# A change to a kernel

A Trainium2 kernel in raw Bass. Each change is traced through the code before it is run; then its result is given, and at the end why.

## The inputs

From the reference program:

~~~python
D_MODEL = 1024
BATCH = 1
SEQ = 1024
DEPTH = 1
HEAD_DIM = 64
N_ATT_HEADS = 6
N_KV_GROUPS = 2
ATT_WIDTH = N_ATT_HEADS * HEAD_DIM
KV_WIDTH = N_KV_GROUPS * HEAD_DIM
N_IDX_HEADS = 8
IDX_DIM = 32
TOPK_MAX = 256
Q_BLOCK = 128
CONV_CHANNELS = 384
SHORT_CONV_K = 3
N_CROSS_HEADS = 4
CROSS_WIDTH = N_CROSS_HEADS * HEAD_DIM
MEM_LEN = 256
N_BRANCHES = 3
D_FF = 2816
FFN_CONV_K = 3
ROPE_THETA = 500000.0
ROPE_FRACTION = 4
NORM_EPS = 1e-6
PROJ_SIZES = (ATT_WIDTH, KV_WIDTH, KV_WIDTH, N_IDX_HEADS * IDX_DIM, IDX_DIM, N_IDX_HEADS,
              3 * CONV_CHANNELS, CROSS_WIDTH, N_BRANCHES * D_MODEL)
PROJ_WIDTH = sum(PROJ_SIZES)
N_MIXERS = 2
N_MEM = 256
MEM_HEADS = 4
MEM_HD = 64
SB_HEADS = 12
SB_HD = 64
SB_BLOCK = 128
HG_HEADS = 6
HG_DK = 128
HG_DV = 128
HG_CHUNK = 64
D_FF_2 = 4 * D_MODEL
D_MIX = SB_HEADS * SB_HD + MEM_HEADS * MEM_HD
SB_PROJ = 3 * SB_HEADS * SB_HD + MEM_HEADS * MEM_HD
N_LAYERS_A = (DEPTH + N_MIXERS - 1) // N_MIXERS
LN_EPS = 1e-5
def setup_inputs(seed=0):
    out = dict(first_inputs(seed))
    for name, value in second_inputs(seed + 1).items():
        if name != "x":
            out[name + "_2"] = value
    return out
def setup_inputs(seed=0):
    import zlib
    import numpy as np
    out = dict(_drawn_inputs(seed))
    spreads = {}
    factors = {'b_gate': 8.0, 'g_mem': 8.0, 'g_ffn': 4.074, 'g_final': 2.702, 'ln_ffn_b_2': 2.782}
    for name, (base, spread) in spreads.items():
        noise = np.random.default_rng([zlib.crc32(name.encode()), seed]).standard_normal(out[name].shape)
        drawn = base * np.exp(spread * noise) if base else spread * noise
        out[name] = __import__('jax').numpy.asarray(drawn.astype(out[name].dtype))
    for name, factor in factors.items():
        out[name] = (out[name] * factor).astype(out[name].dtype)
    return out
~~~

## The kernel

This version passes the check below. Parts that the changes do not touch are left out, as marked.

~~~python
from contextlib import ExitStack
import numpy as np
import concourse.bass as bass
from concourse import mybir
F32 = mybir.dt.float32
F32R = mybir.dt.float32r
ACT = mybir.ActivationFunctionType
ALU = mybir.AluOpType
AX = mybir.AxisListType
P = 128
S = 1024
D = 1024
KB = D // P
TB = S // P
MEM = 256
HD = 64
ATT_H, GROUPS = 6, 2
IDX_H, IDX_D = 8, 32
TOPK = 256
# ... lines 20 to 26 left out
SCALE = HD ** -0.5
IDX_SCALE = (IDX_H * IDX_D) ** -0.5
NEG = -1e30
TAKEN = -3e38
BIG_E = 2.0 ** 60
RAW = 2
# ... lines 33 to 39 left out
T_GATE = 23
T_ATT = T_GATE + 4 * KB
# ... lines 42 to 71 left out
IDX_STEPS = (TB - TOPK // P) * IDX_H
DSA_PLAN = [(i, g) for i in range(TB) for g in range(GROUPS)]
DSA_STEPS = len(DSA_PLAN)
# ... lines 75 to 92 stand in the diff
HEAD_STEPS = 12
PAIR_STEPS = 2 * HEAD_STEPS
STICK_STEPS = SB_H * HEAD_STEPS
# ... lines 96 to 119 left out
def cols(h):
    return slice(0, S) if h is None else slice(512 * h, 512 * h + 512)
# ... lines 122 to 133 left out
def score_at(i):
    return P * (i * (i + 1) // 2)
# ... lines 136 to 139 left out
def build(nc, io, out):
    with ExitStack() as ctx:
        base = (nc.sbuf_base + 31) // 32 * 32
        def at(name, shape, dtype, kib):
            return nc.alloc_sbuf_tensor_at(name, shape, dtype, offset=base + int(kib * 1024))
        def sem(name):
            return ctx.enter_context(nc.semaphore(name))
# ... lines 147 to 154 left out
        mats = {name: at(name, [P, P], F32, 104 + 0.5 * n) for n, name in enumerate(MATRICES)}
        ident, ones = mats["ident"], mats["ones"]
# ... lines 157 to 160 left out
        Y0 = 112
        k_f = at("k_f", [P, S], F32, Y0)
        q_f = at("q_f", [P, 3, S], F32, Y0 + 4)
        v_f = at("v_f", [P, TB, P], F32, Y0 + 16)
        score = at("score", [P, score_at(TB)], F32, Y0 + 20)
# ... lines 166 to 181 left out
        qi_hi, qi_lo = (at(n, [P, 2, IDX_S], F32R, 88 + 6 * m) for m, n in enumerate(("qi_hi", "qi_lo")))
        ki_hi, ki_lo = (at(n, [P, S], F32R, Y0 + 98 + 4 * m) for m, n in enumerate(("ki_hi", "ki_lo")))
        stack_in = at("stack_in", [P, 4 * STACK], F32, Y0 + 36)
        stack_mats = at("stack_mats", [P, 4, STACK], F32R, Y0 + 106)
        ki_stack = at("ki_stack", [P, S], F32R, Y0 + 46)
        qi_stack = at("qi_stack", [P, IDX_H, IDX_S], F32R, Y0 + 50)
        yc_hi = at("yc_hi", [P, 3, S], F32R, Y0 + 74)
# ... lines 189 to 201 stand in the diff
        qc2_f = at("qc2_f", [P, 2, S], F32, Y0 + 38)
        y2_f = at("y2_f", [P, KB, S], F32, Y0 + 38)
        qs_hi, qs_lo, ks = (at(n, [P, 3, S], F32R, Y0 + 12 * m) for m, n in enumerate(("qs_hi", "qs_lo", "ks")))
# ... lines 205 to 207 left out
        sv = at("sv", [P, 3, TB, P], F32R, Y0 + 88)
        sv_t = at("sv_t", [P, S], F32, Y0 + 100)
        out_low = at("out_low", [HD, 2, 512], F32, Y0 + 104)
        stay = [at(f"stay{n}", [P, 512], F32, kib) for n, kib in enumerate((96, 98, 100, 102, 107, Y0 + 36, Y0 + 108))]
        wt_hi, wt_lo = (at(n, [P, 2, 512], F32R, 88 + 4 * m) for m, n in enumerate(("wt_hi", "wt_lo")))
        def par(name, k=0):
# ... lines 214 to 219 stand in the diff
        taps_act, taps_dve = tiny[:, 96:96 + 6 * FG], tiny[:, 128:128 + 6 * FG]
        wi_f = tiny[:, 160:160 + TB * IDX_H].rearrange("p (i h) -> p i h", h=IDX_H)
        dense = ctx.enter_context(nc.psum_tensor("dense", [P, 2, S], F32))
        side = ctx.enter_context(nc.psum_tensor("side", [P, 2, S], F32))
        weights_loaded = [sem(f"weights_loaded{r}") for r in range(RAW)]
        weights_rounded, weights_split = sem("weights_rounded"), sem("weights_split")
        tile_done, first_done = sem("tile_done"), sem("first_of_two_done")
# ... lines 227 to 240 left out
        parts = {n: (sem(n + "_rounded"), sem(n + "_split")) for n in (
            "h", "mem", "ym", "yc", "ya", "merged", "h2", "hidden", "x2", "mem2", "y2", "x3", "hidden2")}
# ... lines 243 to 245 left out
                                                       sem("index_stack_copied"))
        idx_ready, rel_ready, rel_used = sem("index_products"), sem("relu_ready"), sem("relu_used")
        mturned = sem("mem_values_turned")
# ... lines 249 to 260 stand in the diff
        att_sums, att_free, merged_sum = sem("att_out_ready"), pair("att_out_free"), sem("merged_ready")
        tap_ready, taps_done, acted = sem("first_tap_ready"), sem("taps_done"), sem("hidden_gate_ready")
        product_ready, squared = sem("hidden_product_ready"), sem("hidden_squared")
# ... lines 264 to 273 left out
        spill_gate = nc.dram_tensor("spill_gate", [KB, P, S], F32).ap()
        spill_x = nc.dram_tensor("spill_x", [P, KB, S], F32).ap()
        spill_part = nc.dram_tensor("spill_part", [KB, P, S], F32).ap()
        block = ctx.enter_context(nc.Block())
        def att_turn_bank(x):
            return dense[:, 0, 512 * (x % 2):512 * (x % 2) + REP * P]
        def att_out_bank(s):
# ... lines 281 to 288 stand in the diff
            return side[:, 0, 512 * (m % 2) + c0:512 * (m % 2) + 512]
        def z_bank(n):
            return side[:, 1, 512 * (n % 2):512 * (n % 2) + chunk(n)[5]]
        def project_bank(p, c, half):
            return dense[:, 1 if p == 0 and c == 1 else 0, 512 * half:512 * half + 512]
# ... lines 294 to 301 left out
        def emptied(eng, u, i=0, per=0):
            eng.wait_ge(sums_free[u % 2], i * (per // 2) + (u // 2 + 1))
# ... lines 304 to 307 left out
        def out_evicted(eng, norm, u, k, h):
            if h == 0:
                eng.wait_ge(half_evicted, halves_before(norm, k) + 1)
            else:
                emptied(eng, u + k)
        def meet(eng, me, count):
            count[0] += 1
            eng.drain().then_inc(met[me], 1)
            for other in met:
                if other != me:
                    eng.wait_ge(met[other], count[0])
        @block.sync
        def _(sp):
            sp.dma_start(small[:, :], io["small"]).then_inc(consts_in, 16)
            for name in MATRICES[:2]:
                sp.dma_start(mats[name][:, :], io[name]).then_inc(consts_in, 16)
# ... lines 324 to 329 left out
            for name in MATRICES[2:]:
                sp.dma_start(mats[name][:, :], io[name]).then_inc(tables_in, 16)
            sp.dma_start(rope_tab[:, :, :], io["rope_tab"]).then_inc(tables_in, 16)
            sp.dma_start(stack_in[:, :], io["stack_mats"]).then_inc(tables_in, 16)
            with sp.Fori(1, TILES // RAW) as i:
                for r in range(RAW):
                    sp.wait_ge(weights_split, i * RAW + (r - RAW + 1))
                    sp.dma_start(raw[:, r, :], io["w_stream"][bass.ds(i * RAW + r, 1)].rearrange("a p k -> p (a k)")
                                 ).then_inc(weights_loaded[r], 16)
            for r in range(TILES % RAW):
                t = TILES // RAW * RAW + r
                sp.wait_ge(weights_split, t - RAW + 1)
# ... lines 342 to 344 left out
        def _(pool):
            def split(t, r, loads):
                pool.wait_ge(weights_loaded[r], loads)
                pool.tensor_tensor(w_hi[:, r % 2, :], raw[:, r, :], zero[:, 0:1].broadcast_to([P, D]), ALU.add).then_inc(weights_rounded, 1)
                pool.wait_ge(weights_rounded, t + 1)
                pool.tensor_tensor(w_lo[:, r % 2, :], raw[:, r, :], w_hi[:, r % 2, :].bitcast(F32), ALU.subtract
                                   ).then_inc(weights_split, 1)
            pool.memset(zero[:, :], 0.0)
            pool.drain()
# ... lines 354 to 369 left out
            def split_part(t, part):
# ... lines 371 to 374 left out
                if part < 2:
                    done = pool.tensor_tensor(w_hi[:, t % 2, half], raw[:, t % RAW, half],
                                              zero[:, 0:1].broadcast_to([P, 512]), ALU.add)
                    if part == 1:
                        done.then_inc(weights_rounded, 1)
# ... lines 380 to 382 left out
                done = pool.tensor_tensor(w_lo[:, t % 2, half], raw[:, t % RAW, half], w_hi[:, t % 2, half].bitcast(F32),
# ... lines 384 to 410 left out
        def _(pe):
            met_n = [0]
# ... lines 413 to 429 left out
            def tile(t, u, hi=a_hi, lo=a_lo, blocks=KB, width=S, at_block=0, ready=None, i=0, per=(0, 0),
                     done=tile_done):
                s = u % 2
                if u >= 2:
                    pe.wait_ge(sums_free[s], i * (per[1] // 2) + u // 2)
                pe.wait_ge(weights_split, i * per[0] + (t + 1))
                product(t % 2, halves(dense, s, width), hi, lo, blocks, at_block, ready).then_inc(done, 1)
# ... lines 437 to 452 left out
            def half_product(t, o, hi, lo, h, begin, end, blocks, at_block=0):
                for b in range(begin, end):
                    w = slice(P * (at_block + b), P * (at_block + b) + P)
                    pe.matmul(o, w_hi[:, t % 2, w], hi[:, b, cols(h)], start=b == 0, stop=False)
                    pe.matmul(o, w_hi[:, t % 2, w], lo[:, b, cols(h)], start=False, stop=False)
                    last = pe.matmul(o, w_lo[:, t % 2, w], hi[:, b, cols(h)], start=False, stop=b == blocks - 1)
                return last
# ... lines 460 to 565 left out
            for n in range(IDX_H + 1):
                width, head = (S, 0) if n == 0 else (IDX_S, n - 1)
                hi, lo = (ki_hi, ki_lo) if n == 0 else (qi_hi[:, head // 4, :], qi_lo[:, head // 4, :])
# ... lines 569 to 579 left out
            def memory_block(t, b):
                if b == 0:
                    pe.wait_ge(sums_free[t % 2], t // 2)
                    pe.wait_ge(weights_split, t + 1)
# ... lines 584 to 642 left out
            def gate_blocks(i):
                for j in range(2):
                    for c in range(4):
# ... lines 646 to 648 left out
                        else:
                            if isinstance(i, int) and j == 0:
                                pe.wait_ge(parts["yc"][1], 3)
                                pe.wait_ge(parts["ym"][1], 2)
                            tile(t, t, hi=yc_hi, lo=yc_lo, blocks=3, i=i, per=(8, 8), done=first_done)
                            if not isinstance(i, int):
# ... lines 655 to 688 stand in the diff
                att_logits(n)
            for x in range(len(DSA_TURNS) + DSA_LAG):
                if x < len(DSA_TURNS):
                    att_turn(x)
                for n in LOGITS_AT.get(x, ()):
# ... lines 694 to 704 stand in the diff
            for n in range(KB):
                if n == 0:
                    two_tiles(T_WO, T_WO, parts["merged"][1], range(KB))
# ... lines 708 to 710 left out
            def feed(t0, u0, ups, hidden, blocks, per, begin, n0, halve=False):
                def group(i):
# ... lines 713 to 719 left out
                    pe.wait_ge(weights_split, i * per[0] + (t + 1))
                    for m in range(2):
                        u = u0 + ups + m
                        pe.wait_ge(sums_free[u % 2], i * (per[1] // 2) + u // 2)
                        if m == 0:
                            pe.wait_ge(hidden, i * blocks + (n0 + blocks - 1))
                        product(t % 2, halves(dense, u % 2), b_hi, b_lo, blocks - 1, m * blocks, end=False)
                    pe.wait_ge(hidden, i * blocks + (n0 + blocks))
                    for m in range(2):
                        product(t % 2, halves(dense, (u0 + ups + m) % 2), b_hi, b_lo, blocks, m * blocks, begin=blocks - 1
                                ).then_inc(tile_done if m else first_done, 1)
# ... lines 731 to 751 left out
            def project(p, c, half, begin, end):
                t = T_SB + 3 * p + c
                if begin == 0:
                    if half == 0:
                        pe.wait_ge(weights_split, t + 1)
# ... lines 757 to 800 left out
            def values(u):
                head, kind, b = u // HEAD_STEPS, u % HEAD_STEPS // 4, 3 - u % 4
                c0, kb = P * b if kind < 2 else 0, b + 4 * (kind == 1)
# ... lines 804 to 860 left out
        def _(act):
            met_n = [0]
# ... lines 863 to 877 left out
            def high(norm, k, h, src, which):
                act.wait_ge(scaled, KB * (2 * norm + h) + k + 1)
                act.activation(a_hi[:, k, cols(h)], src[:, cols(h)], ACT.Copy).then_inc(parts[which][0], 1)
            def shift(norm, k, h, bias, which):
                act.wait_ge(scaled, KB * (2 * norm + h) + k + 1)
                act.activation(x_res[:, k, cols(h)], third(k)[:, cols(h)], ACT.Identity, bias=par(bias, k)).then_inc(shifted, 1)
                act.drain()
                if which is None:
                    act.dma_start(out[:, k, cols(h)], x_res[:, k, cols(h)]).then_inc(out_stored, 16)
                else:
                    act.activation(a_hi[:, k, cols(h)], x_res[:, k, cols(h)], ACT.Copy).then_inc(parts[which][0], 1)
# ... lines 889 to 910 left out
            for t in range(T_KI, T_MEM):
# ... lines 912 to 914 left out
                act.activation(T[:, t % 2, :], dense[:, t % 2, :], ACT.Copy).then_inc(sums_free[t % 2], 1)
                if t == 1:
                    act.wait_ge(mem_own, 1)
                    act.activation(std[:, 0:2], own_sum[:, 0:2], ACT.Sqrt, bias=EPS_RMS, scale=1.0 / D).then_inc(mem_std, 1)
                    for k in range(KB):
                        act.wait_ge(mem_scaled, k + 1)
                        act.activation(m_hi[:, k, :], m_in[:, k, :], ACT.Copy).then_inc(parts["mem"][0], 1)
            meet(act, "act", met_n)
            def memory_copy(t, u, n, qc):
                act.wait_ge(tile_done, t + 1)
                dst, width = (km_f[:, n, :], MEM) if n < 2 else (vm_t[:, n - 2, :], MEM) if n < 4 else (qc[:, n - 4, :], S)
                act.activation(dst, dense[:, u % 2, 0:width], ACT.Copy).then_inc(sums_free[u % 2], 1)
            act.activation(ki_hi[:, :], ki_f[:, :], ACT.Copy).then_inc(idx_round, 1)
            for t in range(2):
                act.activation(qi_hi[:, t, :], qi_f[:, t, TOPK:S], ACT.Copy).then_inc(idx_round, 1)
            for n in range(IDX_H + 1):
                act.wait_ge(stacked, n + 1)
                act.activation(ki_stack[0:STACK, :] if n == 0 else qi_stack[0:STACK, n - 1, :],
                               side[0:STACK, n % 2, 0:S if n == 0 else IDX_S], ACT.Copy).then_inc(stack_copied, 1)
            for n in range(IDX_STEPS):
# ... lines 935 to 938 left out
                act.activation(T[:, n % 2, 0:P * (i + 1)], side[:, n % 2, 0:P * (i + 1)], ACT.Relu).then_inc(rel_ready, 1)
# ... lines 940 to 942 left out
            def memory(yf, y0, n0):
                meet(act, "act", met_n)
                for n in range(TB + 2):
                    if n < TB:
# ... lines 947 to 949 left out
                        for q in range(4):
                            e = 4 * (n % 2) + q
                            last = act.activation(T[:, n % 2, q * MEM:q * MEM + MEM], side[:, n % 2, q * MEM:q * MEM + MEM],
                                                  ACT.Exp, bias=neg_max[:, e:e + 1], scale=SCALE,
                                                  accum_out=row_sum[:, e:e + 1])
# ... lines 955 to 965 left out
            def copy_turned(n, n0, width):
# ... lines 967 to 969 left out
                act.activation(T[:, 2 + n % 2, 0:width], dense[:, n % 2, 0:width], ACT.Copy).then_inc(lg_tc, 1)
            memory(ym_f, 0, 0)
            act.drain()
            for k in range(2):
                act.activation(ym_hi[:, k, :], ym_f[:, k, :], ACT.Copy).then_inc(parts["ym"][0], 1)
# ... lines 975 to 987 stand in the diff
                if j:
                    act.wait_ge(conv_used, j)
                act.activation(T[:, 0, :], dense[:, t % 2, :], ACT.Copy).then_inc(sums_free[t % 2], 1)
# ... lines 991 to 997 stand in the diff
                for j in range(2):
                    t = T_GATE + 4 * j
                    for c in range(3):
                        b = SMALL["b_gate"] + 3 * j + c
                        act.activation(bias_now[:, :], small[:, b:b + 1] if first else small[:, bass.ds(i * 6 + b, 1)], ACT.Copy)
                        act.drain()
# ... lines 1004 to 1009 left out
                        act.activation(dst, dense[:, (t + c) % 2, :], ACT.Sigmoid, bias=bias_now[:, :]
                                       ).then_inc(sums_free[(t + c) % 2], 1)
                        act.drain()
                        if c == 0:
                            act.dma_start(spill_gate[bass.ds(i * 2 + j, 1)].rearrange("a p s -> p (a s)")
                                          if not first else spill_gate[j], T[:, j, :]).then_inc(gate_spilled[j], 16)
                    act.wait_ge(part_ready, i * 2 + (j + 1))
# ... lines 1017 to 1051 stand in the diff
                    i, g = DSA_PLAN[s]
                    act.wait_ge(d_out, e + 1)
                    act.activation(ya_f[group_rows(g), :, i * P:i * P + P],
                                   att_out_bank(s)[group_rows(g), :].rearrange("p (j q) -> p j q", j=REP), ACT.Copy
                                   ).then_inc(d_taken, 1)
                    if g == GROUPS - 1:
# ... lines 1058 to 1064 stand in the diff
                if j + 2 < KB:
                    fetch(j + 2)
                act.activation(a_hi[:, j, :], T[:, j % 2, :], ACT.Copy).then_inc(parts["merged"][0], 1)
                if j in (KB // 2 - 2, KB - 2):
# ... lines 1069 to 1071 left out
            act.activation(m_hi[:, :, :], m_in[:, :, :], ACT.Copy).then_inc(parts["mem2"][0], 1)
# ... lines 1073 to 1089 left out
            def gated(i, t0, n_f, f0, per):
                cols = SMALL["taps_ff"] + 6 * f0
                act.drain()
                act.activation(taps_act[:, 0:6 * n_f], small[:, bass.ds(i * (6 * FG) + cols, 6 * n_f)]
                               if not isinstance(i, int) else small[:, cols:cols + 6 * n_f], ACT.Copy)
                act.drain()
                for f in range(n_f):
                    for c in range(2):
# ... lines 1098 to 1103 left out
                        act.activation(T[:, slot, :], dense[:, u % 2, :], ACT.Copy,
                                       scale=taps_act[:, 6 * f + 3 * c + 2:6 * f + 3 * c + 3]).then_inc(tap_ready, 1)
# ... lines 1106 to 1108 left out
                    act.activation(b_hi[:, f, :], T[:, 2 * (f % 2), :], ACT.Copy).then_inc(parts["hidden"][0], 1)
# ... lines 1110 to 1113 left out
            def round_weights(n):
                t = T_KV2 + n
                act.wait_ge(tile_done, t - 1)
                act.wait_ge(weights_split, t)
                act.wait_ge(weights_loaded[t % RAW], 16 * (t // RAW) + 16)
                act.activation(w_hi[:, t % 2, :], raw[:, t % RAW, :], ACT.Copy).then_inc(weights_rounded, 1)
# ... lines 1120 to 1145 left out
            def take_q(p, half):
# ... lines 1147 to 1151 left out
                for e in range(2):
                    if 2 * p + e >= 3:
                        act.wait_ge(z_ready, HEAD_STEPS * (2 * p + e - 2))
                    for d in range(2):
                        last = act.activation(qs_hi[HD * d:HD * d + HD, (2 * p + e) % 3, x], src[HD * e:HD * e + HD, :], ACT.Copy,
                                              scale=SCALE)
# ... lines 1158 to 1265 left out
        def _(dve):
            met_n = [0]
# ... lines 1268 to 1327 left out
            def low(dst, k, src, which, n):
                dve.wait_ge(parts[which][0], n)
                dve.tensor_tensor(dst[1], src, dst[0].bitcast(F32), ALU.subtract).then_inc(parts[which][1], 1)
# ... lines 1331 to 1358 left out
            dve.drain()
# ... lines 1360 to 1370 left out
            def rotate(t, tab, dst, n_turned, v):
# ... lines 1372 to 1375 left out
                dve.drain()
                dve.tensor_tensor(dst, T[:, t % 2, :], T[:, 2 + t % 2, :], ALU.add).then_inc(roped, 1)
            dve.wait_ge(turned, 1)
            dve.tensor_tensor(T[:, 3, :], side[:, 0, :], rope_tab[:, 0, :], ALU.mult).then_inc(turn_free[0], 1)
            dve.wait_ge(turned, 2)
            dve.tensor_tensor(T[:, 2, :], side[:, 1, :], rope_tab[:, 1, :], ALU.mult).then_inc(turn_free[1], 1)
            dve.drain()
            dve.tensor_tensor(ki_f[:, :], T[:, 2, :], T[:, 3, :], ALU.add)
            dve.wait_ge(turned, 3)
            dve.tensor_copy(tiny[:, 160:160 + TB * IDX_H], side[:, 0, 0:TB * IDX_H]).then_inc(turn_free[0], 1)
            dve.drain().then_inc(roped, 1)
# ... lines 1387 to 1391 left out
            dve.tensor_copy(v_f[:, :, :], side[:, 1, :].rearrange("p (b d) -> p b d", d=P)).then_inc(turn_free[1], 1)
            meet(dve, "dve", met_n)
            dve.wait_ge(idx_round, 1)
            dve.tensor_tensor(ki_lo[:, :], ki_f[:, :], ki_hi[:, :].bitcast(F32), ALU.subtract).then_inc(idx_split, 1)
# ... lines 1396 to 1400 left out
            for n in range(IDX_STEPS):
                i, h = TOPK // P + n // IDX_H, n % IDX_H
                w = P * (i + 1)
                sc = score[:, score_at(i):score_at(i) + w]
                dve.wait_ge(rel_ready, n + 1)
                if h == 0:
                    dve.tensor_scalar(sc, T[:, n % 2, 0:w], wi_f[:, i, h:h + 1], None, ALU.mult).then_inc(rel_used, 1)
                else:
                    dve.drain()
                    dve.scalar_tensor_tensor(sc, T[:, n % 2, 0:w], wi_f[:, i, h:h + 1], sc, ALU.mult, ALU.add
                                             ).then_inc(rel_used, 1)
# ... lines 1412 to 1418 stand in the diff
                    dve.max(best[:, i - TOPK // P, :], score[:, score_at(i):score_at(i + 1)])
                dve.drain()
                for i in range(TOPK // P, TB):
                    sc = score[:, score_at(i):score_at(i + 1)]
                    dve.match_replace(sc, best[:, i - TOPK // P, :], sc, TAKEN)
                dve.drain()
            def memory(n0, layer):
                dve.wait_ge(mturned, layer + 1)
                dve.tensor_copy(vm_f[:, :, :], side[:, 0, 0:512].rearrange("p (m d) -> p m d", m=2))
                meet(dve, "dve", met_n)
                for n in range(TB):
# ... lines 1430 to 1433 left out
                    dve.drain()
# ... lines 1435 to 1437 left out
                    dve.reciprocal(inv_sum[:, e:e + 4], row_sum[:, e:e + 4])
                    dve.drain()
                    for q in range(4):
                        pq = T[:, n % 2, q * MEM:q * MEM + MEM]
                        last = dve.tensor_scalar(pq, pq, inv_sum[:, e + q:e + q + 1], None, ALU.mult)
                    last.then_inc(lg_p, 1)
            memory(0, 0)
            for k in range(2):
                low((ym_hi[:, k, :], ym_lo[:, k, :]), k, ym_f[:, k, :], "ym", k + 1)
# ... lines 1447 to 1461 stand in the diff
                    topk_round()
                emptied(dve, t)
                dve.wait_ge(tile_done, t + 2)
                dve.tensor_tensor(T[:, 1, :], dense[:, (t + 1) % 2, :], T[:, 0, :], ALU.mult
                                  ).then_inc(sums_free[(t + 1) % 2], 1)
                dve.drain().then_inc(conv_used, 1)
                dve.tensor_scalar(T[:, 2, :], T[:, 1, :], par("taps_short", 3 * j + 2), None, ALU.mult)
                for d in (1, 2):
                    dve.drain()
                    dve.scalar_tensor_tensor(T[:, 2, d:S], T[:, 1, 0:S - d], par("taps_short", 3 * j + 2 - d), T[:, 2, d:S],
                                             ALU.mult, ALU.add)
                dve.drain()
                dve.wait_ge(tile_done, t + 3)
                dve.tensor_tensor(T[:, 2, :], dense[:, (t + 2) % 2, :], T[:, 2, :], ALU.mult
# ... lines 1476 to 1482 stand in the diff
                    t = T_GATE + 4 * j
                    for _ in range(4 if isinstance(i, int) and j else 3):
                        topk_round()
# ... lines 1486 to 1488 left out
                    dve.wait_ge(first_done, i * 2 + (j + 1))
                    dve.tensor_tensor(g1, dense[:, (t + 3) % 2, :], g1, ALU.mult).then_inc(sums_free[(t + 3) % 2], 1)
                    dve.wait_ge(tile_done, i * 8 + (t + 4))
                    dve.tensor_tensor(g2, side[:, j, :], g2, ALU.mult).then_inc(branch_free[j], 1)
# ... lines 1493 to 1541 stand in the diff
                    src = dense[:, t % 2, :] if j % 2 == 0 else side[:, m % 2, :]
                    if j >= 2:
                        dve.wait_ge(parts["merged"][1], j - 1)
                    dve.wait_ge(fetched[j % 2], 32 * (j // 2 + 1))
                    if j % 2 == 0:
                        dve.wait_ge(first_done, 8 + m + 1)
                    else:
                        dve.wait_ge(tile_done, t + 1)
                    dve.tensor_tensor(T[:, j % 2, :], src, back[:, 2 * (j % 2), :], ALU.mult
                                      ).then_inc(sums_free[t % 2] if j % 2 == 0 else att_free[m % 2], 1)
                    dve.drain()
# ... lines 1553 to 1559 left out
            def evict_half(norm, k, h, u, add):
                c = cols(h)
                if h is None:
                    add(k, c, dense[:, u % 2, :]).then_inc(sums_free[u % 2], 1)
# ... lines 1564 to 1566 left out
                add(k, c, half_bank(norm, k, h)).then_inc(half_evicted if h == 0 else sums_free[u % 2], 1)
# ... lines 1568 to 1603 left out
            def down(i, t0, u0, per, n0, behind=None, scale=1.0, tiles=KB):
                for n in range(tiles):
                    u = u0 + n
                    if n % 2 == 0:
                        dve.wait_ge(first_done, i * (KB // 2) + (n0 + n // 2 + 1))
# ... lines 1609 to 1618 left out
            def gated(i, t0, u0, n_f, f0, per, n0, behind=None):
                cols = SMALL["taps_ff"] + 6 * f0
                dve.drain()
                dve.tensor_copy(taps_dve[:, 0:6 * n_f], small[:, bass.ds(i * (6 * FG) + cols, 6 * n_f)]
                                if not isinstance(i, int) else small[:, cols:cols + 6 * n_f])
                dve.drain()
                for f in range(n_f):
                    for c in range(2):
                        u, slot = u0 + 2 * f + c, 2 * (f % 2) + c
                        dve.wait_ge(tap_ready, i * (2 * FG) + (2 * (f0 + f) + c + 1))
                        for d in (1, 2):
# ... lines 1630 to 1632 left out
                            if d == 1:
                                dve.drain()
                        last.then_inc(sums_free[u % 2], 1)
                        dve.drain().then_inc(taps_done, 1)
# ... lines 1637 to 1845 left out
        at = 0
        for w, rows, cols in parts:
# ... lines 1848 to 1857 left out
    def cols(o, j=0):
        return slice(o + P * j, o + P * j + P)
# ... lines 1860 to 1926 left out
    for n, half in ((0, 4), (2, 8)):
# ... lines 1928 to 1967 left out
~~~

## The check

Each version is built for the chip and then run in the instruction-level simulator with its race detector on. The run must end, and the outputs must be finite and agree with the reference within bounds. A version can fail by a data race, a semaphore race, a deadlock, NaN or inf, wrong values, a read of memory that it has not written, or a refusal by the build. The simulator fills memory that was never written with NaN and refuses most reads of bytes that still belong to an earlier tile.

## Change 1, to the kernel above

~~~diff
--- before.py
+++ after.py
@@ -75,18 +75,14 @@
 REP = ATT_H // GROUPS
 DSA_TURNS = [(s, kb) for s, (i, g) in enumerate(DSA_PLAN) for kb in range(i + 1)]
 DSA_X0 = [DSA_TURNS.index((s, 0)) for s in range(DSA_STEPS)] + [len(DSA_TURNS)]
-DSA_LEAD, DSA_LAG, DSA_STRIPS = 3, 2, 9
+DSA_LEAD, DSA_LAG, DSA_STRIPS, DSA_QUERIES = 3, 2, 9, 4
 def logits_at(s, j):
     first, last = DSA_X0[s - 2] - 1, DSA_X0[s - 1] - 2
     return first + (last - first) * j // (REP - 1)
 LOGITS_AT = {}
 for _n in range(REP * DSA_LEAD, REP * DSA_STEPS):
     LOGITS_AT.setdefault(logits_at(_n // REP, _n % REP), []).append(_n)
-DUP_AT = {logits_at(s, 0) - 1: s for s in range(DSA_LEAD + 2, DSA_STEPS)}
-def on_dve(x):
-    return x % 3 == 2
-def copies_before(x):
-    return (x // 3, x - x // 3)[0 if on_dve(x) else 1]
+QUERIES_AT = {logits_at(s - 1, 0): s for s in range(DSA_QUERIES, DSA_STEPS)}
 IDX_S = S - TOPK
 STACK = 3 * IDX_D
 MATRICES = ("ident", "ones", "swap_att", "swap_idx", "rep_ki", "rep_swap_ki", "causal_q", "strict_q")
@@ -189,13 +185,14 @@
         yc_lo = at("yc_lo", [P, 3, S], F32R, Y0 + 86)
         gates = at("gates", [P, 4, S], F32, Y0 + 38)
         ya_f = at("ya_f", [P, 3, S], F32, Y0 + 38)
-        ya_hi = at("ya_hi", [P, 3, S], F32R, Y0 + 50)
-        ya_lo = at("ya_lo", [P, 3, S], F32R, Y0 + 62)
-        back = at("back", [P, 4, S], F32, Y0 + 74)
-        k_stack = at("k_stack", [P, GROUPS, S], F32R, Y0 + 98)
+        ya_hi = at("ya_hi", [P, 3, S], F32R, Y0 + 58)
+        ya_lo = at("ya_lo", [P, 3, S], F32R, Y0 + 70)
+        back = at("back", [P, 4, S], F32, Y0 + 82)
+        kk_hi = [at(f"kk_hi{g}", [P, S], F32R, Y0 + (98, 102)[g]) for g in range(GROUPS)]
+        kk_lo = [at(f"kk_lo{g}", [P, S], F32R, Y0 + (106, 54)[g]) for g in range(GROUPS)]
         strips = [at(f"strip{n}", [P, S], F32, 24 + 4 * n) for n in range(DSA_STRIPS)]
         pt = at("att_probs_t", [P, 4, REP * P], F32, 60)
-        qd_hi, qd_lo = (at(n, [P, 2, REP, P], F32R, 96 + 3 * m) for m, n in enumerate(("qd_hi", "qd_lo")))
+        qq = at("qq", [P, DSA_QUERIES, REP, P], F32R, 96)
         x_res = at("x_res", [P, KB, S], F32, Y0)
         b_hi = at("b_hi", [P, FG, S], F32R, Y0 + 38)
         b_lo = at("b_lo", [P, FG, S], F32R, Y0 + 54)
@@ -214,6 +211,7 @@
             return small[:, SMALL[name] + k:SMALL[name] + k + 1]
         own_sum, own_total, own_square = tiny[:, 232:240], tiny[:, 240:248], tiny[:, 248:256]
         row_max, neg_max = tiny[:, 0:8], tiny[:, 8:16]
+        row_least = neg_max
         row_sum, inv_sum = tiny[:, 16:24], tiny[:, 24:32]
         std, rstd = tiny[:, 32:40], tiny[:, 40:48]
         best = tiny[:, 48:96].rearrange("p (b e) -> p b e", e=8)
@@ -249,12 +247,11 @@
         lg_ready, lg_max, lg_exp, lg_p = sem("logits_ready"), sem("row_max_ready"), sem("exp_ready"), sem("probs_ready")
         lg_t, lg_tc, lg_o, lg_oc = (sem("probs_turned"), sem("probs_copied"), sem("heads_ready"), sem("heads_copied"))
         k_round, k_low = sem("att_keys_rounded"), sem("att_keys_split")
-        dup_round, dup_split = sem("queries_rounded"), sem("queries_split")
-        d_ready, d_max, d_exp, d_probs = (sem("att_logits_ready"), sem("att_row_max_ready"), sem("att_exp_ready"),
-                                          sem("att_probs_ready"))
-        d_turned, d_copied_act, d_copied_dve = (sem("att_probs_turned"), sem("att_probs_copied_act"),
-                                                sem("att_probs_copied_dve"))
-        d_out, d_taken = sem("att_values_done"), sem("att_heads_copied")
+        q_high, q_low = sem("att_queries_rounded"), sem("att_queries_split")
+        d_ready, d_least, d_exp, d_probs = (sem("att_logits_ready"), sem("att_row_least_ready"), sem("att_exp_ready"),
+                                            sem("att_probs_ready"))
+        d_turned, d_copied, d_out, d_taken = (sem("att_probs_turned"), sem("att_probs_copied"), sem("att_values_done"),
+                                              sem("att_heads_copied"))
         conv_used = sem("conv_gate_used")
         part_ready, branch_free = sem("partial_ready"), pair("branch_free")
         gate_spilled, part_spilled, fetched = pair("gate_spilled"), pair("partial_spilled"), pair("fetched")
@@ -281,8 +278,8 @@
             return dense[:, 1, 512 * (s % 2):512 * (s % 2) + REP * P]
         def group_rows(g):
             return slice(HD * g, HD * g + HD)
-        def probs_copied(eng, x):
-            eng.wait_ge(d_copied_dve if on_dve(x) else d_copied_act, copies_before(x) + 1)
+        def strip_of(n):
+            return strips[n % DSA_STRIPS][:, 0:P * (DSA_PLAN[n // REP][0] + 1)]
         def out_bank(kind, c0=0):
             return dense[:, 1, 512 * (kind > 0) + c0:512 * (kind > 0) + 512]
         def turn_bank(m, c0=0):
@@ -655,34 +652,36 @@
                                 pe.wait_ge(branch_free[j], i)
                             product(t % 2, halves(side, j), ym_hi, ym_lo, 2, at_block=3).then_inc(tile_done, 1)
             repeat(pe, 4, gate_blocks)
-            meet(pe, "pe", met_n)
             pe.wait_ge(k_low, GROUPS)
+            for s in range(2):
+                pe.wait_ge(branch_free[s], 4)
+                emptied(pe, T_ATT - 2 + s)
             def att_logits(n):
                 s, j = n // REP, n % REP
                 i, g = DSA_PLAN[s]
-                pe.wait_ge(dup_split, s + 1)
+                pe.wait_ge(q_low, s + 1)
                 if n >= 2:
-                    pe.wait_ge(d_max, n - 1)
+                    pe.wait_ge(d_least, n - 1)
                 for c in range(0, P * (i + 1), 512):
                     e = min(P * (i + 1), c + 512)
-                    pe.matmul(side[:, n % 2, c:e], qd_hi[:, s % 2, j, :], k_stack[:, g, c:e], start=True, stop=False)
-                    last = pe.matmul(side[:, n % 2, c:e], qd_lo[:, s % 2, j, :], k_stack[:, g, c:e], start=False, stop=True)
+                    pe.matmul(side[:, n % 2, c:e], qq[:, s % DSA_QUERIES, j, :], kk_hi[g][:, c:e], start=True, stop=False)
+                    last = pe.matmul(side[:, n % 2, c:e], qq[:, s % DSA_QUERIES, j, :], kk_lo[g][:, c:e], start=False, stop=True)
                 last.then_inc(d_ready, 1)
             def att_turn(x):
                 s, kb = DSA_TURNS[x]
                 if kb == 0:
                     pe.wait_ge(d_probs, REP * (s + 1))
                 if x >= 2:
-                    probs_copied(pe, x - 2)
+                    pe.wait_ge(d_copied, x - 1)
                 for j in range(REP):
                     last = pe.transpose(att_turn_bank(x)[:, j * P:j * P + P],
-                                        strips[(REP * s + j) % DSA_STRIPS][:, kb * P:kb * P + P], ident[:, :])
+                                        strip_of(REP * s + j)[:, kb * P:kb * P + P], ident[:, :])
                 last.then_inc(d_turned, 1)
             def att_values(x):
                 s, kb = DSA_TURNS[x]
                 if kb == 0 and s >= 2:
                     pe.wait_ge(d_taken, s - 1)
-                probs_copied(pe, x)
+                pe.wait_ge(d_copied, x + 1)
                 pe.matmul(att_out_bank(s), v_f[:, kb, :], pt[:, x % 4, :], start=kb == 0, stop=kb == DSA_PLAN[s][0]
                           ).then_inc(d_out, 1)
             for n in range(REP * DSA_LEAD):
@@ -694,11 +693,16 @@
                     att_logits(n)
                 if x >= DSA_LAG:
                     att_values(x - DSA_LAG)
-            meet(pe, "pe", met_n)
+            pe.wait_ge(weights_split, T_ATT + 1)
+            pe.wait_ge(parts["ya"][1], TB // 2)
+            half_product(T_ATT, dense[:, T_ATT % 2, cols(0)], ya_hi, ya_lo, 0, 0, 3, 3)
+            pe.wait_ge(d_taken, DSA_STEPS)
             pe.wait_ge(parts["ya"][1], TB)
+            half_product(T_ATT, dense[:, T_ATT % 2, cols(1)], ya_hi, ya_lo, 1, 0, 3, 3).then_inc(first_done, 1)
             for n in range(KB // 2):
                 t = T_ATT + n
-                tile(t, t, hi=ya_hi, lo=ya_lo, blocks=3, done=first_done)
+                if n:
+                    tile(t, t, hi=ya_hi, lo=ya_lo, blocks=3, done=first_done)
                 if n >= 2:
                     pe.wait_ge(att_free[n % 2], n // 2)
                 product(t % 2, halves(side, n % 2), ya_hi, ya_lo, 3, at_block=3).then_inc(tile_done, 1)
@@ -975,13 +979,14 @@
             meet(act, "act", met_n)
             def round_queries(s):
                 i, g = DSA_PLAN[s]
-                if s >= 2:
-                    act.wait_ge(d_ready, REP * (s - 1))
+                if s >= DSA_QUERIES:
+                    act.wait_ge(d_ready, REP * (s - DSA_QUERIES + 1))
+                act.activation(qq[group_rows(g), s % DSA_QUERIES, :, :], q_f[group_rows(g), :, i * P:i * P + P], ACT.Copy,
+                               scale=-SCALE).then_inc(q_high, 1)
+            for g in range(GROUPS):
                 for half in (g, 1 - g):
-                    last = act.activation(qd_hi[group_rows(half), s % 2, :, :], q_f[group_rows(g), :, i * P:i * P + P], ACT.Copy)
-                last.then_inc(dup_round, 1)
-            for g in range(GROUPS):
-                act.activation(k_stack[group_rows(g), g, :], k_f[group_rows(g), :], ACT.Copy).then_inc(k_round, 1)
+                    last = act.activation(kk_hi[g][group_rows(half), :], k_f[group_rows(g), :], ACT.Copy)
+                last.then_inc(k_round, 1)
             for j in range(3):
                 t = T_CONV + 3 * j
                 act.wait_ge(tile_done, t + 1)
@@ -991,7 +996,7 @@
                 act.wait_ge(yc_ready, j + 1)
                 act.activation(yc_hi[:, j, :], T[:, 2, :], ACT.Copy).then_inc(parts["yc"][0], 1)
             act.wait_ge(parts["yc"][1], 3)
-            for s in range(2):
+            for s in range(DSA_QUERIES):
                 round_queries(s)
             def gate_blocks(i):
                 first = isinstance(i, int)
@@ -1017,35 +1022,32 @@
                     act.dma_start(spill_part[bass.ds(i * 2 + j, 1)].rearrange("a p s -> p (a s)")
                                   if not first else spill_part[j], gates[:, 2 * j, :]).then_inc(part_spilled[j], 16)
             repeat(act, 4, gate_blocks)
+            act.preload_act_table_set("exp_and_others")
+            def fetch(j):
+                act.dma_start(back[:, 2 * (j % 2), :], spill_gate[j]).then_inc(fetched[j % 2], 16)
+                act.dma_start(back[:, 2 * (j % 2) + 1, :], spill_part[j]).then_inc(fetched[j % 2], 16)
+            def exponentials(n):
+                e = n % 8
+                act.wait_ge(d_least, n + 1)
+                act.activation(strip_of(n), strip_of(n), ACT.Exp, bias=row_least[:, e:e + 1], scale=-1.0,
+                               accum_out=row_sum[:, e:e + 1]).then_inc(d_exp, 1)
+            for n in range(REP * DSA_LEAD):
+                exponentials(n)
             for j in range(2):
                 act.wait_ge(gate_spilled[j], 64)
                 act.wait_ge(part_spilled[j], 64)
-            meet(act, "act", met_n)
-            def fetch(j):
-                act.dma_start(back[:, 2 * (j % 2), :], spill_gate[j]).then_inc(fetched[j % 2], 16)
-                act.dma_start(back[:, 2 * (j % 2) + 1, :], spill_part[j]).then_inc(fetched[j % 2], 16)
-            fetch(0)
-            fetch(1)
-            def exponentials(n):
-                w, e = P * (DSA_PLAN[n // REP][0] + 1), n % 8
-                act.wait_ge(d_max, n + 1)
-                act.activation(strips[n % DSA_STRIPS][:, 0:w], strips[n % DSA_STRIPS][:, 0:w], ACT.Exp, bias=neg_max[:, e:e + 1],
-                               scale=SCALE, accum_out=row_sum[:, e:e + 1]).then_inc(d_exp, 1)
-            for s in range(DSA_LEAD):
-                for j in range(REP):
-                    exponentials(REP * s + j)
-                    if j == 0:
-                        round_queries(s + 2)
             for x in range(len(DSA_TURNS) + DSA_LAG + 1):
-                if x < len(DSA_TURNS) and not on_dve(x):
+                if x < len(DSA_TURNS):
                     act.wait_ge(d_turned, x + 1)
                     if x >= 4:
                         act.wait_ge(d_out, x - 3)
-                    act.activation(pt[:, x % 4, :], att_turn_bank(x), ACT.Copy).then_inc(d_copied_act, 1)
+                    act.activation(pt[:, x % 4, :], att_turn_bank(x), ACT.Copy).then_inc(d_copied, 1)
+                if x in (2, 4):
+                    fetch(x // 2 - 1)
                 for n in LOGITS_AT.get(x, ()):
                     exponentials(n)
-                if x in DUP_AT:
-                    round_queries(DUP_AT[x])
+                if x in QUERIES_AT:
+                    round_queries(QUERIES_AT[x])
                 e = x - DSA_LAG - 1
                 if e >= 0 and e + 1 in DSA_X0:
                     s = DSA_X0.index(e + 1) - 1
@@ -1058,7 +1060,6 @@
                         act.wait_ge(d_taken, s + 1)
                         act.activation(ya_hi[:, :, i * P:i * P + P], ya_f[:, :, i * P:i * P + P], ACT.Copy
                                        ).then_inc(parts["ya"][0], 1)
-            meet(act, "act", met_n)
             act.dma_start(m_in[:, :, :], io["mem2_t"]).then_inc(mem2_loaded, 16)
             for j in range(KB):
                 act.wait_ge(merged_sum, j + 1)
@@ -1412,7 +1413,8 @@
             dve.drain()
             for i in range(TB):
                 e = score_at(i + 1)
-                dve.tensor_tensor(score[:, e - P:e], score[:, e - P:e], mats["causal_q"][:, :], ALU.add)
+                dve.tensor_tensor(score[:, e - P:e], score[:, e - P:e], mats["causal_q"][:, :],
+                                  ALU.add if i >= TOPK // P else ALU.subtract)
             dve.drain()
             def topk_round():
                 for i in range(TOPK // P, TB):
@@ -1447,15 +1449,16 @@
             meet(dve, "dve", met_n)
             def split_queries(s):
                 i, g = DSA_PLAN[s]
-                dve.wait_ge(dup_round, s + 1)
-                for half in (g, 1 - g):
-                    last = dve.tensor_tensor(qd_lo[group_rows(half), s % 2, :, :], q_f[group_rows(g), :, i * P:i * P + P],
-                                             qd_hi[group_rows(g), s % 2, :, :].bitcast(F32), ALU.subtract)
-                last.then_inc(dup_split, 1)
+                dve.wait_ge(q_high, s + 1)
+                dve.scalar_tensor_tensor(qq[group_rows(1 - g), s % DSA_QUERIES, :, :], q_f[group_rows(g), :, i * P:i * P + P], -SCALE,
+                                         qq[group_rows(g), s % DSA_QUERIES, :, :].bitcast(F32), ALU.mult, ALU.subtract
+                                         ).then_inc(q_low, 1)
             for g in range(GROUPS):
                 dve.wait_ge(k_round, g + 1)
-                dve.tensor_tensor(k_stack[group_rows(1 - g), g, :], k_f[group_rows(g), :],
-                                  k_stack[group_rows(g), g, :].bitcast(F32), ALU.subtract).then_inc(k_low, 1)
+                for half in (g, 1 - g):
+                    last = dve.tensor_tensor(kk_lo[g][group_rows(half), :], k_f[group_rows(g), :],
+                                             kk_hi[g][group_rows(g), :].bitcast(F32), ALU.subtract)
+                last.then_inc(k_low, 1)
             for j in range(3):
                 t = T_CONV + 3 * j
                 with dve.Fori(0, 3 if j == 2 else 2):
@@ -1476,7 +1479,7 @@
                                   ).then_inc(sums_free[(t + 2) % 2], 1)
                 dve.drain().then_inc(yc_ready, 1)
                 low((yc_hi[:, j, :], yc_lo[:, j, :]), j, T[:, 2, :], "yc", j + 1)
-            for s in range(2):
+            for s in range(DSA_QUERIES):
                 split_queries(s)
             def gate_blocks(i):
                 for j in range(2):
@@ -1493,49 +1496,36 @@
                     dve.drain()
                     dve.tensor_tensor(g1, g1, g2, ALU.add).then_inc(part_ready, 1)
             repeat(dve, 4, gate_blocks)
-            meet(dve, "dve", met_n)
             def mask(n):
                 s, e = n // REP, n % 8
                 i = DSA_PLAN[s][0]
-                w = P * (i + 1)
-                sc = score[:, score_at(i):score_at(i) + w]
+                sc = score[:, score_at(i):score_at(i + 1)]
                 if i >= TOPK // P and n % (REP * GROUPS) == 0:
-                    dve.tensor_scalar(sc, sc, TAKEN / 2, NEG, ALU.is_gt, ALU.mult)
+                    dve.tensor_scalar(sc, sc, TAKEN / 2, -NEG, ALU.is_gt, ALU.mult)
                     dve.drain()
                 dve.wait_ge(d_ready, n + 1)
                 if s >= 3:
                     dve.wait_ge(d_turned, DSA_X0[s - 2])
-                dve.tensor_tensor_reduce(out=strips[n % DSA_STRIPS][:, 0:w], in0=side[:, n % 2, 0:w], in1=sc, scale=1.0,
-                                         scalar=TAKEN, op0=ALU.add, op1=ALU.max, accum_out=row_max[:, e:e + 1])
-                dve.drain()
-                dve.tensor_scalar(neg_max[:, e:e + 1], row_max[:, e:e + 1], -SCALE, None, ALU.mult).then_inc(d_max, 1)
+                dve.tensor_tensor_reduce(out=strip_of(n), in0=side[:, n % 2, 0:P * (i + 1)], in1=sc, scale=1.0, scalar=-TAKEN,
+                                         op0=ALU.add, op1=ALU.min, accum_out=row_least[:, e:e + 1]).then_inc(d_least, 1)
             def normalise(n):
-                w, e = P * (DSA_PLAN[n // REP][0] + 1), n % 8
+                e = n % 8
                 dve.wait_ge(d_exp, n + 1)
                 dve.reciprocal(inv_sum[:, e:e + 1], row_sum[:, e:e + 1])
                 dve.drain()
-                dve.tensor_scalar(strips[n % DSA_STRIPS][:, 0:w], strips[n % DSA_STRIPS][:, 0:w], inv_sum[:, e:e + 1], None,
-                                  ALU.mult).then_inc(d_probs, 1)
+                dve.tensor_scalar(strip_of(n), strip_of(n), inv_sum[:, e:e + 1], None, ALU.mult).then_inc(d_probs, 1)
             for n in range(REP * DSA_LEAD + 2):
                 if n < REP * DSA_LEAD:
                     mask(n)
-                    if n % REP == 0:
-                        split_queries(n // REP + 2)
                 if n >= 2:
                     normalise(n - 2)
             for x in range(len(DSA_TURNS)):
-                if on_dve(x):
-                    dve.wait_ge(d_turned, x + 1)
-                    if x >= 4:
-                        dve.wait_ge(d_out, x - 3)
-                    dve.tensor_copy(pt[:, x % 4, :], att_turn_bank(x)).then_inc(d_copied_dve, 1)
+                if x in QUERIES_AT:
+                    split_queries(QUERIES_AT[x])
                 for n in LOGITS_AT.get(x, ()):
                     mask(n)
                 for n in LOGITS_AT.get(x - 1, ()):
                     normalise(n)
-                if x in DUP_AT:
-                    split_queries(DUP_AT[x])
-            meet(dve, "dve", met_n)
             for j in range(KB + 1):
                 if j < KB:
                     t, m = T_ATT + j // 2, j // 2
~~~

### Trace

**Step 1. The hunks in order.**
- Constants: `DSA_QUERIES = 4` added; `DUP_AT`, `on_dve` and `copies_before` removed; `QUERIES_AT` added.
- Buffers: `ya_hi`, `ya_lo` and `back` move to Y0+58, 70 and 82; `k_stack` becomes `kk_hi` (Y0+98, 102) and `kk_lo` (Y0+106, 54); `qd_hi/qd_lo` become `qq`, 6 KiB at 96.
- `row_least` aliases `neg_max`.
- Semaphores: `q_high/q_low`, `d_least` and one `d_copied` replace the older ones.
- `strip_of` replaces `probs_copied`.
- PE: a meet becomes waits on `branch_free` and `emptied`; logits use `qq` against `kk_hi/kk_lo`; the closing meet becomes two `half_product` calls.
- ACT: queries are rounded into `qq` scaled by -SCALE; keys are copied to both halves; `fetch` moves to x = 2 and 4; all turned copies go to ACT; two meets go.
- DVE: the mask sign is flipped, the reduction takes a min, the queries and keys are split anew, and `split_queries` moves to the front of each trip; two meets go.

**Step 2. Sizes and addresses.** `qq` is 4·3·128·4 = 6144 bytes, 96 to 102 KiB, the range that `qd_hi` and `qd_lo` filled. `gates` ends at Y0+54, `kk_lo[1]` takes 54 to 58, `ya_hi` 58 to 70, `ya_lo` 70 to 82, `back` 82 to 98, `kk_hi` 98 to 106 and `kk_lo[0]` 106 to 110. These do not overlap one another. The addresses of `ym_f`, `ym_hi` and `m_in` are left out, so overlap with them is not judged.

**Step 3. Does the arithmetic still give softmax?** `qq` holds hi(-SCALE·q) in group rows g and the remainder in rows 1-g; both halves of `kk_hi[g]` hold rounded k, and both halves of `kk_lo[g]` its remainder. The two matmuls sum to -SCALE·q·k. Masked entries get `-NEG` = +1e30, the row takes a min, and `Exp` with `scale=-1.0` and bias min gives exp(min - strip). That is the usual stabilised form. For i < 2 the diagonal block becomes score minus `causal_q`; the initial fill of those scores is in left-out lines. In `split_queries` both SBUF inputs start at the group's own partition, so the Trainium skill's VectorE hang with inputs starting in different quadrants does not arise.

**Step 4. Are the banks free when PE enters attention?** T_GATE is 23 and T_ATT is 23 + 32 = 55. `emptied(pe, 53)` waits `sums_free[1]` ≥ 27 and `emptied(pe, 54)` waits `sums_free[0]` ≥ 28; tiles 1 to 53 odd are 27 and 0 to 54 even are 28. `branch_free[s]` ≥ 4 covers four trips of the gate loop. Both halves of `dense` and of `side` are covered.

**Step 5. Slot reuse in `qq`.** For s = 4, `round_queries` waits `d_ready` ≥ 3·(4-4+1) = 3, which is every logit of s = 0, the former user of slot 0. For s = 15 it waits 36, the end of s = 11. Slot reuse is ordered.

**Step 6. Trip tables by hand.** Turns per step s are 1, 1, 2, 2, 3, 3, 4, 4 and so on, so `DSA_X0` = 0, 1, 2, 4, 6, 9, 12, 16, 20, 25, 30, 36, 42, 49, 56, 64, 72.
- `logits_at(3, j)`: first = X0[1]-1 = 0 and last = X0[2]-2 = 0, so `LOGITS_AT[0]` = [9, 10, 11].
- `logits_at(4, j)`: first 1, last 2, so n = 12 and 13 at x = 1 and n = 14 at x = 2.
- `QUERIES_AT` keys are `logits_at(s - 1, 0)`: s = 4 at 0, s = 5 at 1, s = 6 at 3, s = 10 at X0[7]-1 = 15, and s = 15 at X0[12]-1 = 41.

The keys are distinct. Each key for s is exactly the trip where the first logit of s-1 appears. The order inside a trip therefore matters on both engines.

**Step 7. The prologues.** ACT runs `round_queries(0..3)`, leaving `q_high` = 4; DVE runs `split_queries(0..3)`, leaving `q_low` = 4. PE issues logits 0 to 8, needing `q_low` ≥ 3 at most. DVE masks 0 to 8 and normalises 0 to 8; ACT does `exponentials(0..8)`. After this `d_least` = 9, `d_exp` = 9 and `d_probs` = 9. Masks 0 to 8 have s ≤ 2 and take no `d_turned` wait, so this stretch ends.

**Step 8. Trip x = 0: who moves first?** PE runs turn 0 (`d_probs` ≥ 3 holds), then logits 9 to 11 for s = 3, needing `q_low` ≥ 4, which holds. `att_logits(9)` needs `d_least` ≥ 8, and `att_logits(10)` needs 9; both hold. Logit 11 needs `d_least` ≥ 10.

ACT copies turn 0, then in printed order:
`for n in LOGITS_AT.get(x, ()): exponentials(n)`
`if x in QUERIES_AT: round_queries(QUERIES_AT[x])`
So `exponentials(9)` comes first, and it executes `act.wait_ge(d_least, n + 1)`, that is `d_least` ≥ 10.

DVE, in printed order:
`if x in QUERIES_AT: split_queries(QUERIES_AT[x])`
`for n in LOGITS_AT.get(x, ()): mask(n)`
So `split_queries(4)` comes first, and it executes `dve.wait_ge(q_high, s + 1)`, that is `q_high` ≥ 5.

Can anything raise `q_high` to 5? Its printed increment is in `round_queries`; the fifth call is the one at x = 0 on ACT, behind `exponentials(9)`. Can anything raise `d_least` to 10? Its increment is in `mask`, and `mask(9)` sits on DVE behind `split_queries(4)`. ACT waits for DVE and DVE waits for ACT. Each wait stands earlier in its own instruction stream than the increment the other needs.

**Step 9. Could an escape exist?** The replaced DVE code put `split_queries(DUP_AT[x])` after the masks and normalisations of the trip, while ACT rounded after its exponentials, so that order did not cross. Here the split moved to the front while ACT's rounding stayed behind. Four slots do not help: the `d_ready` ≥ 3 wait inside `round_queries(4)` is long satisfied, but the call is never reached. The printed ACT and DVE lines around both places are contiguous, so no left-out line can move them. PE stalls too, at logit 11.

**Step 10. Remaining places, briefly.** The first `half_product` writes `dense[:, 1, 0:512]`, also the bank of s = 14, before `d_taken` ≥ 16. The last `att_values` waits for a `d_copied` that follows the s = 14 head copy on ACT's strict FIFO queue, so that order closes. `fetch` at x = 2 comes after `d_turned` ≥ 3, behind PE's gate products that read `yc_hi` and `yc_lo`. `row_least[n % 8]` is rewritten only after `normalise(n - 8)` has waited on that exponential.

**Step 11. Weighing.** The cycle of step 8 holds on every schedule, at the first trip of the turn loop, and does not depend on data. No earlier fault was found in the printed lines; an overlap with an unprinted buffer is only a possibility. The expected result is a hang: DVE waiting on `q_high` ≥ 5 and ACT on `d_least` ≥ 10.

Verdict before the run: it deadlocks (chance of passing: 2 in 100).

### Result

The version deadlocked.

~~~text
DeadlockException: Deadlock detected!
simulate(): machine quiescent with 36 timeline(s) still parked — deadlock:
  core 0 I-11501: parked on SemWait { wait: SyncWait { sync_type: semaphore, id: 200, ant_name: Some("att_row_least_ready"), wait_mode: sem_ge_imm, wait_value: Some(10), wait_reg: None }, receive_overhead_ns: 8 }
  core 0 I-14793: parked on SemWait { wait: SyncWait { sync_type: semaphore, id: 197, ant_name: Some("att_queries_rounded"), wait_mode: sem_ge_imm, wait_value: Some(5), wait_reg: None }, receive_overhead_ns: 7 }
  core 0 I-17185: parked on SemWait { wait: SyncWait { sync_type: semaphore, id: 103, ant_name: Some("weights_split"), wait_mode: sem_ge_reg, wait_value: None, wait_reg: Some("SP_tmp_168") }, receive_overhead_ns: 0 }
[cut]
~~~

## Trying a fix

Step 8 found this fault. Instruction I-11501, parked on `att_row_least_ready` ≥ 10, is the wait of `exponentials(9)`; I-14793, parked on `att_queries_rounded` ≥ 5, is that of `split_queries(4)`. The repair moves ACT's rounding ahead, which keeps the changed DVE order. The rest of the message is cut.

~~~diff
--- before.py
+++ after.py
@@ -1045,8 +1045,8 @@
                 if x in (2, 4):
                     fetch(x // 2 - 1)
+                if x in QUERIES_AT:
+                    round_queries(QUERIES_AT[x])
                 for n in LOGITS_AT.get(x, ()):
                     exponentials(n)
-                if x in QUERIES_AT:
-                    round_queries(QUERIES_AT[x])
                 e = x - DSA_LAG - 1
                 if e >= 0 and e + 1 in DSA_X0:
~~~

`round_queries(4)` needs only `d_ready` ≥ 3, so `q_high` reaches 5 before ACT waits for `d_least` ≥ 10. Later calls need logits of step s-4, issued in earlier trips, and turn x needs no mask of trip x. Counts and addresses stay the same, and the slot wait still guards `qq`. The main risk is a second fault behind the hang, such as an unprinted buffer overlapping after the removed meets, so a pass is likely but not certain. Chance of passing: 85 in 100.

The patched version passed the check.

The pass confirms that the hang is gone and no second fault shows in this check; the patched version was not run on a chip. The patch cures the crossing and adds no wait. It gives up only that a trip's exponentials go before the rounding. Moving `split_queries` behind the masks on DVE would likely do too. "issued in earlier trips" is false for s = 5 and 6: those logits precede the loop.

## Why change 1 failed

The rule comes from the code: an engine passes its waits in program order, so a wait that stands ahead of an increment on one engine must not need an increment that stands behind a wait for the first on another. Before the change, DVE placed `split_queries` after the trip's masks and normalisations, which protected the same ACT order. A chip would hang too (not run); the Trainium skill's page on debugging hangs lists an unsatisfiable set of semaphore waits as a cause.

The trace in hindsight. Step 8 decided it, resting on the trip tables of step 6 and the counts of step 7, and these hold. Recounted, `DSA_X0`, the keys 0, 1, 3, 15 and 41, and the waits 27, 28, 3 and 36 hold as well.

Step 2 left overlap with unprinted buffers open, and step 3 left open how scores for i < 2 are first filled; both rested on left-out lines. The patched version keeps those addresses and that code, so neither fails this check, which says nothing of a chip. Step 10 named no second fault, and the run showed none.

To carry over. When a call that waits on another engine moves within a loop trip, run the first trip on both engines in printed order: check that the two waits do not both stand ahead of the increment the other engine needs.
